# A change to a kernel

A Trainium2 kernel in raw Bass. Each change is traced through the code before it is run; then its result is given, and at the end why.

## The inputs

From the reference program:

~~~python
D_MODEL = 1024
BATCH = 1
SEQ = 256
DEPTH = 2
CHUNK = 64
Q_BLOCK = 128
EPS = 1e-6
NEG_INF = -1e30
GM_WIDTH = 512
GM_GROUPS = 4
GM_CH = GM_WIDTH // GM_GROUPS
GM_SPAN = 128
MLA_HEADS = 4
MLA_Q_RANK = 256
MLA_KV_RANK = 128
MLA_NOPE = 128
MLA_ROPE = 64
MLA_V = 128
ROPE_THETA = 10000.0
DIFF_HEADS = 4
DIFF_HEAD = 64
DIFF_V = 2 * DIFF_HEAD
REL_BUCKETS = 32
REL_MAX_DIST = 128
N_BRANCH = 3
BRANCH_WIDTH = 512
FFN_DENSE = 2816
N_EXPERTS = 8
TOP_K = 2
FFN_EXPERT = 3584
N_DENSE = (DEPTH + 1) // 2
N_MOE = DEPTH // 2
A_COLS = 2 * GM_WIDTH
C_Q_COLS = DIFF_HEADS * 2 * DIFF_HEAD
C_K_COLS = DIFF_HEADS * 2 * DIFF_HEAD
C_V_COLS = DIFF_HEADS * DIFF_V
IN_SIZES = (A_COLS, MLA_Q_RANK, MLA_KV_RANK, MLA_ROPE, C_Q_COLS, C_K_COLS, C_V_COLS)
IN_SPLITS = tuple(int(v) for v in np.cumsum(IN_SIZES)[:-1])
IN_WIDTH = int(sum(IN_SIZES))
kernel_name = 'hybrid_gmlp_mla_diffattn_moe_encoder'
~~~

The reference program's inputs, by name, type and shape:

~~~text
x: float32 [1, 256, 1024]
g_mix: float32 [2, 1024]
w_in: float32 [2, 1024, 3008]
gm_ln_g: float32 [2, 512]
gm_ln_b: float32 [2, 512]
gm_w_s: float32 [2, 4, 128, 128]
gm_b_s: float32 [2, 4, 128]
mla_g_cq: float32 [2, 256]
mla_g_ckv: float32 [2, 128]
mla_w_uq: float32 [2, 256, 768]
mla_w_ukv: float32 [2, 128, 1024]
diff_lq1: float32 [2, 64]
diff_lk1: float32 [2, 64]
diff_lq2: float32 [2, 64]
diff_lk2: float32 [2, 64]
diff_g_sub: float32 [2, 128]
rel_bias: float32 [32, 4]
w_gate: float32 [2, 3, 1024, 1024]
b_gate: float32 [2, 3, 1024]
w_branch: float32 [2, 3, 512, 1024]
w_o: float32 [2, 1024, 1024]
g_ffn: float32 [2, 1024]
ffn_w1: float32 [1, 1024, 2816]
ffn_w3: float32 [1, 1024, 2816]
ffn_w2: float32 [1, 2816, 1024]
moe_router: float32 [1, 1024, 8]
moe_w1: float32 [1, 8, 1024, 3584]
moe_w3: float32 [1, 8, 1024, 3584]
moe_w2: float32 [1, 8, 3584, 1024]
g_final: float32 [1024]
~~~

## The kernel

This version passes the check below. Parts that the changes do not touch are left out, as marked.

~~~python
import math
from contextlib import ExitStack
import concourse.bass as bass
from concourse import mybir
F32 = mybir.dt.float32
F32R = mybir.dt.float32r
I32 = mybir.dt.int32
ALU = mybir.AluOpType
ACT = mybir.ActivationFunctionType
AX = mybir.AxisListType
P = 128
TOKENS, D, DEPTH = 256, 1024, 2
NB = TOKENS // P
# ... lines 14 to 23 left out
FD, FE, NE = 2816, 3584, 8
# ... lines 25 to 28 left out
SLOT = P
EXTRA = 2 * TOKENS // (SLOT + 1)
SLOTS = NE + EXTRA
# ... lines 32 to 34 left out
PLAN = "WLWWL"
LIGHT, CAP = PLAN.count("L") + 1, 64
RANKED = NE - 1
LOOP = len(PLAN)
assert PLAN[0] == "W"
def is_light(s):
    return PLAN[s] == "L"
def lights_before(s):
    return PLAN[:s].count("L")
def wides_before(s):
    return s - (lights_before(s) if isinstance(s, int) else LIGHT - 1)
def slot_row(s):
    if isinstance(s, int) and s < LOOP:
        if is_light(s):
            return SLOT + CAP * lights_before(s)
        return SLOT * wides_before(s) + (CAP * (LIGHT - 1) if s else 0)
# ... lines 51 to 57 stand in the diff
    return min(PAIR, FE - PAIR * p)
def pair_units(p):
    return pair_width(p) // 256
ORDER = [(p, m, q) for p, m in ((0, 0), (0, 1), (1, 0), (1, 1), (0, 2), (2, 0), (2, 1), (1, 2), (3, 0), (3, 1), (2, 2), (3, 2))
         for q in range(pair_units(p))]
UNITS = len(ORDER)
assert UNITS == 42 and pair_width(PAIRS - 1) == 512
def unit_end(p, m):
    return max(n for n, (p2, m2, _) in enumerate(ORDER) if (p2, m2) == (p, m))
TURNS = [10, 10, 19, 19, 31, 31, 37]
TAKEN = [14, 14, 23, 23, 35, 35, 40]
# ... lines 69 to 92 left out
T_IOTA = T_TRI + P
# ... lines 94 to 112 left out
def group_units(g):
    if g >= G_O:
        return [MIX_UNITS - 4 + g - G_O, MIX_UNITS - 2 + g - G_O]
    first = sum(1 if i in G_BRS else 2 for i in range(g))
# ... lines 117 to 133 left out
def nth_use(key):
    at = [k for k, _ in USES].index(key)
    bank = USES[at][1]
    return bank, sum(b == bank for _, b in USES[:at + 1])
def lambda_init(layer):
    return 0.8 - 0.6 * math.exp(-0.3 * layer)
def encoder(nc, ins, out):
    ctx = ExitStack()
    with ctx:
        arena_bytes = 212480
        base = -(-nc.sbuf_base // 512) * 512
        ctx.enter_context(nc.sbuf_tensor("arena", [P, arena_bytes // 4], F32))
# ... lines 146 to 159 left out
        X = keep("X", [P, NB, D])
# ... lines 161 to 176 left out
        eps = keep("eps", [P, 1])
# ... lines 178 to 180 left out
        nrs = keep("nrs", [P, 5, NB])
# ... lines 182 to 264 left out
        Gm = w("Gm", o + 8192, [P, NB, SLOT])
# ... lines 266 to 268 left out
        ysb = at("ysb", over_h + 8192, [SLOT, D])
        hid = at("hid", over_h + 12288, [SLOT, PAIR])
        eahi = at("eahi", over_mask, [P, 8, SLOT], F32R)
        xs = xn[:, 0, :]
        ea32 = at("ea32", over_mask, [P, 8, CAP])
        last32 = at("last32", over_xn + 4096, [P, 4, CAP])
# ... lines 275 to 288 left out
        qS = keep("qS", [P, NB, SLOTS + 1])
# ... lines 290 to 299 left out
        place_of = keep("place_of", [P, RANKED])
        ranks = keep("ranks", [P, RANKED, RANKED])
        by_rank = keep("by_rank", [P, RANKED])
        rank_row = keep("rank_row", [P, RANKED])
        final = keep("final", [P, EXTRA + 1])
# ... lines 305 to 309 left out
        he32 = keep("he32", [P, KD, CAP])
        mark = keep("mark", [P, 1])
# ... lines 312 to 317 left out
        of_last = keep("of_last", [P, 2, NB, RANKED])
        in_last = keep("in_last", [P, 2, NB])
        chosen = keep("chosen", [P, 4, NB])
        rowi = keep("rowi", [P, 2, NB], I32)
        big = [ctx.enter_context(nc.psum_tensor(f"big{i}", [P, 2, 512], F32)) for i in range(2)]
        small = ctx.enter_context(nc.psum_tensor("small", [P, 4, 512], F32))
        def sem(name):
            return ctx.enter_context(nc.semaphore(name))
# ... lines 326 to 412 left out
        first_hehi = sem("first_hehi")
        first_he = sem("first_he")
        routed = sem("routed")
        eraw_in = [sem(f"eraw_in{i}") for i in range(RING)]
        ehi_ready = sem("ehi_ready")
        elo_ready = sem("elo_ready")
        eunit_done = sem("eunit_done")
        g_ready = sem("g_ready")
        zero_ready = sem("zero_ready")
        zeroed = sem("zeroed")
        rows_ready = sem("rows_ready")
# ... lines 424 to 430 stand in the diff
        early_in = sem("early_in")
        early_scaled = sem("early_scaled")
        early_added = sem("early_added")
        gg_ready = sem("gg_ready")
        gather_done = sem("gather_done")
        he_ready = sem("he_ready")
        sil_done = sem("sil_done")
        act_done = sem("act_done")
        ahi_ready = sem("ahi_ready")
        alo_ready = sem("alo_ready")
        hid_turned = sem("hid_turned")
# ... lines 442 to 444 left out
        y_ready = sem("y_ready")
# ... lines 446 to 452 left out
        xs_all = nc.dram_tensor("xs_all", [slot_row(SLOTS) + SLOT, D], F32, kind="Internal")
        y_all = nc.dram_tensor("y_all", [slot_row(SLOTS), D], F32, kind="Internal")
        w_in, w_gate, w_branch, w_o = ins["w_in"], ins["w_gate"], ins["w_branch"], ins["w_o"]
        def mixer_unit(l, u):
            g = next(g for g in range(MIX_GROUPS) if u in group_units(g))
            j = group_units(g).index(u)
# ... lines 459 to 462 left out
            elif g in G_GATES:
                n, half = divmod(G_GATES.index(g), 2)
                src = w_gate[l, n, 512 * j:512 * j + 512, 512 * half:512 * half + 512]
            elif g in G_BRS:
                n, half = divmod(G_BRS.index(g), 2)
# ... lines 468 to 502 left out
        def turn_tiles(t):
            p, half = divmod(t, 2)
            part = slice(4 * half, 4 * half + 4)
# ... lines 506 to 513 left out
        def bc(ap, axis, shape):
            return ap.unsqueeze(axis).to_broadcast(shape)
        block = ctx.enter_context(nc.Block())
        @block.sync
        def _(sp):
            for b in range(NB):
                sp.dma_start(X[:, b, :], ins["x"][0, b * P:(b + 1) * P, :]).then_inc(x_in[b], 16)
# ... lines 521 to 531 left out
            def load_expert(s, e, first=False):
                for n in range(UNITS):
# ... lines 534 to 541 left out
                    src = ins["experts"][bass.ds(e, 1), n, :, :].rearrange("e p n -> p (e n)")
# ... lines 543 to 545 left out
            last = sp.value_load(metai[0:1, SLOTS:SLOTS + 1], min_val=NE - 1, max_val=SLOTS - 1)
            with sp.Fori(1, last + 1) as s:
                e = sp.value_load(metai[0:1, bass.ds(s, 1)], min_val=0, max_val=NE - 1)
# ... lines 549 to 554 left out
        def _(pool):
            pool.dma_start(rb[:, :], ins["rel_bias"]).then_inc(rel_in, 16)
            pool.dma_start(onehot[:, :], ins["onehot"]).then_inc(rel_in, 16)
            def gate_bias(l):
                bank, n = nth_use((l, "WS"))
                for i in range(6):
# ... lines 561 to 566 left out
                    part = slice(512 * (i % 2), 512 * (i % 2) + 512)
# ... lines 568 to 586 left out
            line = bass.AP(bias_line, 0, [[0, P], [1, skew_row]])
# ... lines 588 to 590 left out
            for b, (c, keys) in enumerate(((0, P), (P, TOKENS))):
                src = bass.AP(skew, TOKENS - 1 - b * P, [[skew_row - 1, P], [width, HEADS], [1, keys]])
# ... lines 593 to 597 left out
            for i in range(TABLE_BLOCKS):
                pool.wait_ge(unit_done, MIX_UNITS + 6 + 3 * i // 2)
                r = min(SLOT * i, slot_row(SLOTS))
                pool.dma_start(xs_all[r:r + SLOT, :], zeros[:, :]).then_inc(zeroed, 16)
            for s in range(NE - 1, SLOTS):
                pool.wait_ge(unit_done, MIX_UNITS + 6 + 3 * (s + TABLE_BLOCKS + 1 - NE) // 2)
                done = y_out if s == NE - 1 else zeroed
                pool.dma_start(y_all[slot_row(s):slot_row(s) + SLOT, :], zeros[:, :]).then_inc(done, 16)
            pool.wait_ge(x_ready, 8)
            middle_weights(1)
            gate_bias(1)
            pool.wait_ge(freed[3], nth_use((DEPTH - 1, "MT3"))[1])
            row = ins["g_final"].rearrange("(a d) -> a d", a=1).to_broadcast([P, D])
            pool.dma_start(gfin[:, :], row).then_inc(fin_in, 16)
            for b in range(NB):
                pool.wait_ge(xn_ready[b], 1)
            pool.wait_ge(rows_ready, 1)
            for c in range(2):
                for b in range(NB):
                    pool.indirect_dma_start(xs_all[:, :], bass.IndirectOffsetOnAxis(ap=rowi[:, c, b:b + 1], axis=0),
# ... lines 618 to 624 stand in the diff
            last = pool.value_load(metai[0:1, SLOTS:SLOTS + 1], min_val=NE - 1, max_val=SLOTS - 1)
            def result_waited(s):
                pool.wait_ge(marked, 2 * s - 1)
                pool.wait_ge(he_ready, 2 * s)
                pool.tensor_tensor(mark[:, :], eps[:, :], eps[:, :], ALU.add).then_inc(marked, 1)
                slot_in(s + 1)
                pool.wait_ge(marked, 2 * s)
                pool.wait_ge(y_ready, s)
                pool.tensor_tensor(mark[:, :], eps[:, :], eps[:, :], ALU.add).then_inc(marked, 1)
            for s in range(1, LOOP + 1):
                result_waited(s)
# ... lines 636 to 649 stand in the diff
                c, b = divmod(i, NB)
                if i:
                    pool.wait_ge(early_added, i)
                pool.indirect_dma_start(ysb[:, :], None, y_all[:, :],
                                        bass.IndirectOffsetOnAxis(ap=rowi[:, c, b:b + 1], axis=0)).then_inc(early_in, 16)
                pool.wait_ge(early_in, 16 * (i + 1))
                pool.tensor_scalar(ysb[:, :], ysb[:, :], chosen[:, 2 + c, b:b + 1], None, ALU.mult).then_inc(early_scaled, 1)
                pool.wait_ge(early_scaled, i + 1)
                pool.tensor_tensor(X[:, b, :], X[:, b, :], ysb[:, :], ALU.add).then_inc(early_added, 1)
        LQK_LOADS = 4
        MIX_LOADS = 5
        BLOCK_COLS = ((0, P), (P, TOKENS))
        def norm_place(n, k):
            if n == 2:
                return (big[1][:, k // 2, :] if k < 4 else small[:, 2 * (k // 2) - 4, :])[:, 256 * (k % 2):256 * (k % 2) + 256]
# ... lines 665 to 667 left out
        def first_place(k):
            t = (small[:, 3, :], small[:, 2, :], small[:, 1, :], big[1][:, 0, :])[k // 2]
            return t[:, SLOT * (k % 2):SLOT * (k % 2) + SLOT]
        def gather_place(i, k):
            return big[i][:, 1, SLOT * k:SLOT * k + SLOT]
# ... lines 673 to 675 left out
        def _(act):
# ... lines 677 to 692 left out
            def squares_of(n):
                for half in range(2):
                    for b in range(NB if n else 1):
                        if n:
                            act.wait_ge(x_ready, 4 * n - 4 + 2 * half + b + 1)
                        part = slice(512 * half, 512 * half + 512)
                        i = act.activation(xn[:, b, part], X[:, b, part], ACT.Square,
                                           accum_out=nss[:, n, half, b:b + 1])
                i.then_inc(ss_ready, 1)
            def deviation(n):
                act.wait_ge(var_ready, n + 1)
                act.activation(nsd[:, n, :], nvar[:, n, :], ACT.Sqrt, scale=1.0 / D, bias=eps[:, :]).then_inc(sd_ready, 1)
            def norm(n, gain, u):
                if n == 0:
                    act.activation(warm[:, 0:1], eps[:, :], ACT.Sqrt)
# ... lines 708 to 738 left out
            def mixer(l):
# ... lines 740 to 743 left out
                act.activation(flat2(qdT[:, :, :]), flat2(big[0][:, :, :]), ACT.Copy).then_inc(qd_ready, 1)
# ... lines 745 to 747 left out
                for b in range(NB):
                    i = act.activation(csb[:, b, :], big[0][:, b, 0:CW], ACT.Copy, scale=nrs[:, 2 * l, b:b + 1])
# ... lines 750 to 758 left out
                for b in range(NB):
                    i = act.activation(vsb[:, b, :], big[0][:, b, :], ACT.Gelu_apprx_tanh, scale=nrs[:, 2 * l, b:b + 1],
# ... lines 761 to 764 left out
                for b in range(NB):
                    i = act.activation(usb[:, b, :], big[1][:, b, :], ACT.Gelu_apprx_tanh, scale=nrs[:, 2 * l, b:b + 1])
# ... lines 767 to 864 left out
            def gathered(s, i):
                act.wait_ge(gather_done, 2 * (s - 1) + i + 1)
# ... lines 867 to 870 left out
            def outputs(s):
                act.wait_ge(eunit_done, UNITS * s + UNITS)
                if isinstance(s, int) and is_light(s):
                    act.activation(ysb[:, 0:512], small[:, 0, :], ACT.Copy).then_inc(y_ready, 1)
                else:
                    act.activation(ysb[:, :], flat2(small[0:SLOT, 0:2, :]), ACT.Copy).then_inc(y_ready, 1)
            def turned(s, t):
                act.wait_ge(hid_turned, HE * wides_before(s) + t + 1)
                hi, _ = turn_tiles(t)
                act.activation(hi.rearrange("p a n -> p (a n)"), small[:, turn_bank(t), :], ACT.Copy).then_inc(ahi_ready, 1)
            def slot(s, first=False):
                for n in range(UNITS):
# ... lines 883 to 894 left out
                    if n == 3 and not first:
                        act.wait_ge(y_out, 16 * s)
                        outputs(s - 1)
                    for p in range(PAIRS):
                        if n == unit_end(p, 0) + 4:
                            act.wait_ge(eunit_done, UNITS * s + unit_end(p, 0) + 1)
                            if p:
                                act.wait_ge(hid_turned, HE * wides_before(s) + 2 * p)
# ... lines 903 to 916 left out
            def light_slot(s, i, final=False):
                for n in range(UNITS):
                    if n == 3:
                        act.wait_ge(y_out, 16 * s)
# ... lines 921 to 956 left out
            act.activation(nsd[:, 3, :], nvar[:, 3, :], ACT.Sqrt, scale=1.0 / D, bias=eps[:, :]).then_inc(sd_ready, 1)
# ... lines 958 to 960 left out
            for b in range(NB):
                act.activation(xn[:, b, :], X[:, b, :], ACT.Copy, scale=nrs[:, 3, b:b + 1]).then_inc(xn_ready[b], 1)
# ... lines 963 to 974 left out
            last = act.value_load(metai[0:1, SLOTS:SLOTS + 1], min_val=NE - 1, max_val=SLOTS - 1)
# ... lines 976 to 979 left out
            act.wait_ge(eunit_done, UNITS * last + UNITS)
            act.activation(ysb[:, 0:512], small[:, 0, :], ACT.Copy).then_inc(y_half, 1)
            act.activation(warm[:, 4:5], eps[:, :], ACT.Sqrt)
            def last_scale(b):
                act.wait_ge(var_ready, 4 + b + 1)
                act.activation(nsd[:, 4, b:b + 1], nvar[:, 4, b:b + 1], ACT.Sqrt, scale=1.0 / D,
                               bias=eps[:, :]).then_inc(sd_ready, 1)
# ... lines 987 to 1000 left out
        def _(dve):
            steps = [0]
            def own(ins):
                steps[0] += 1
                ins.then_inc(dve_step, 1)
                dve.wait_ge(dve_step, steps[0])
# ... lines 1007 to 1024 left out
            def norm_scale(n):
                dve.wait_ge(sd_ready, n + 1)
                dve.reciprocal(nrs[:, n, :], nsd[:, n, :]).then_inc(rs_ready, 1)
# ... lines 1028 to 1084 left out
            def unit_lo(s, n):
                dve.wait_ge(ehi_ready, UNITS * wides_before(s) + n + 1)
# ... lines 1087 to 1096 left out
            def mixer(l):
                u0 = l * LAYER0_UNITS
                norm(2 * l, R_MIX + KD * l, u0)
                if l == 0:
                    split_to(0)
                    dve.wait_ge(bias_made, 1)
                    dve.tensor_copy(tv[:, :], big[1][0:HEADS, 0, 0:2 * TOKENS - 1]).then_inc(bias_taken, 1)
# ... lines 1104 to 1118 left out
                dve.tensor_tensor(kdT[:, :, :], flat2(big[1][:, :, :]).rearrange("p (h n) -> p h n", h=HEADS),
                                  bc(rsb, 1, [P, HEADS, TOKENS]), ALU.mult).then_inc(kd_ready, 1)
# ... lines 1121 to 1136 left out
                if l:
                    dve.wait_ge(zeroed, 16 * (TABLE_BLOCKS + SLOTS - NE))
                    dve.wait_ge(y_out, 16)
# ... lines 1140 to 1181 left out
                dve.tensor_tensor(vsb[:, :, :], vsb[:, :, :], bc(lnb[:, :], 1, [P, NB, GM]), ALU.add).then_inc(v_ready, 1)
# ... lines 1183 to 1278 left out
                dve.tensor_tensor(o3, o3, bc(st[:, 7, :], 2, [P, NB * HEADS, P]), ALU.mult).then_inc(odn_ready, 1)
# ... lines 1280 to 1309 left out
                def add(b, g):
# ... lines 1311 to 1315 left out
                    dve.tensor_tensor(part, part, big[g % 2][:, b, :], ALU.add).then_inc(x_ready, 1)
# ... lines 1317 to 1335 left out
            def dense():
                norm(1, R_FFN, MIX_UNITS)
                scale_taken(1)
                for f in range(FSTEPS):
# ... lines 1340 to 1344 left out
                    dve.tensor_tensor(fsil[:, 0:nt, :], flat2(big[0][:, :, :])[:, 0:n].rearrange("p (t n) -> p t n", t=nt),
                                      bc(rsb, 1, [P, nt, TOKENS]), ALU.mult).then_inc(fz_ready, 1)
# ... lines 1347 to 1368 left out
            dve.memset(eps[:, :], EPS).then_inc(eps_ready, 1)
# ... lines 1370 to 1379 left out
            dve.tensor_copy(lgT[:, :], big[0][0:NE, 0, 0:TOKENS]).then_inc(lgt_ready, 1)
# ... lines 1381 to 1387 left out
            own(dve.tensor_tensor(p2, other, mine, ALU.is_equal))
            own(dve.tensor_tensor(p2, p2, low, ALU.mult))
            own(dve.tensor_tensor(p1, p1, p2, ALU.add))
            own(dve.tensor_reduce(rank[:, :, :], p1, AX.X, ALU.add))
            dve.tensor_scalar(sel[:, :, :], rank[:, :, :], 2.0, None, ALU.is_lt).then_inc(sel_ready, 1)
            own(dve.tensor_reduce(lmax[:, :], lg[:, :, :], AX.X, ALU.max, negate=True))
            norm_scale(3)
            dve.tensor_tensor(lmax[:, :], lmax[:, :], nrs[:, 3, :], ALU.mult).then_inc(lmax_ready, 1)
# ... lines 1396 to 1398 left out
            own(dve.tensor_scalar(qS[:, :, 0:NE], pos[:, :, :], -1.0, None, ALU.add))
            iota = tab[:, T_IOTA:T_IOTA + SLOT]
            def picked():
                for b in range(NB):
                    i = dve.tensor_scalar(Gm[:, b, :], iota, qS[:, b, 0:1], nrs[:, 3, b:b + 1], ALU.is_equal, ALU.mult)
                i.then_inc(g_ready, 1)
            def gated():
                for j, part in enumerate((qS, gS)):
                    i = dve.tensor_tensor(of_last[:, j, :, :], part[:, :, 1:NE], bc(ranks[:, LIGHT - 1, :], 1, [P, NB, RANKED]),
                                          ALU.mult)
                own(i)
                own(dve.tensor_reduce(in_last[:, :, :], of_last[:, :, :, :], AX.X, ALU.add))
                for b in range(NB):
                    for half in range(2):
                        i = dve.tensor_scalar(Gg[:, b, CAP * half:CAP * half + CAP], iota[:, 0:CAP], in_last[:, 0, b:b + 1],
                                              in_last[:, 1, b:b + 1], ALU.is_equal, ALU.mult)
                i.then_inc(gg_ready, 1)
            def gathered(s, i):
                dve.wait_ge(hehi_ready, 2 * (wides_before(s) - 1) + i + 1)
# ... lines 1418 to 1422 left out
            def gate_values():
# ... lines 1424 to 1426 left out
                own(dve.tensor_reduce(lsum[:, :], ex[:, :, :], AX.X, ALU.add))
# ... lines 1428 to 1431 left out
            def ranked():
                dve.wait_ge(counts_read, 1)
                others = counts[:, 1:NE]
                shape = [P, RANKED, RANKED]
                less, even = (t[:, 0, 0:RANKED * RANKED].rearrange("p (e f) -> p e f", e=RANKED) for t in (pair, pair2))
                before = tab[:, T_LOW:T_LOW + NE * NE].rearrange("p (e f) -> p e f", e=NE)[:, 1:NE, 1:NE]
                dve.tensor_tensor(less, bc(others, 1, shape), bc(others, 2, shape), ALU.is_lt)
                own(dve.tensor_tensor(even, bc(others, 1, shape), bc(others, 2, shape), ALU.is_equal))
                own(dve.tensor_tensor(even, even, before, ALU.mult))
                own(dve.tensor_tensor(less, less, even, ALU.add))
                own(dve.tensor_reduce(place_of[:, :], less, AX.X, ALU.add))
                dve.tensor_scalar(room[:, 1:NE], place_of[:, :], float(LIGHT), float(CAP - SLOT), ALU.is_lt, ALU.mult)
                own(dve.tensor_tensor(ranks[:, :, :], bc(place_of[:, :], 1, shape), bc(tab[:, T_IOTA:T_IOTA + RANKED], 2, shape),
                                      ALU.is_equal))
                dve.tensor_scalar(room[:, 1:NE], room[:, 1:NE], float(SLOT), None, ALU.add)
                own(dve.tensor_tensor(even, ranks[:, :, :], bc(tab[:, T_EID + 1:T_EID + NE], 1, shape), ALU.mult))
                own(dve.tensor_reduce(by_rank[:, :], even, AX.X, ALU.add))
                for i in range(1, LOOP):
                    dve.tensor_copy(meta[:, i:i + 1], by_rank[:, rank_of_slot(i):rank_of_slot(i) + 1])
                dve.tensor_copy(meta[:, LOOP:NE - 1], by_rank[:, RANKED - (NE - 1 - LOOP):RANKED])
            def extra_slots():
                own(dve.tensor_tensor(need[:, :], counts[:, :], room[:, :], ALU.is_gt))
                dve.tensor_reduce(meta[:, SLOTS:SLOTS + 1], need[:, :], AX.X, ALU.add)
                own(dve.tensor_tensor(mm[:, :, :], tab[:, T_TRIM:T_TRIM + NM * NM].rearrange("p (m n) -> p m n", n=NM),
                                      bc(need[:, :], 1, [P, NM, NM]), ALU.mult))
                dve.tensor_scalar(meta[:, SLOTS:SLOTS + 1], meta[:, SLOTS:SLOTS + 1], float(NE - 1), None, ALU.add)
                own(dve.tensor_reduce(idx[:, :], mm[:, :, :], AX.X, ALU.add))
                for i in range(EXTRA):
                    d = dve.scalar_tensor_tensor(pick[:, i, :], idx[:, :], float(i), need[:, :], ALU.is_equal, ALU.mult)
                own(d)
                own(dve.tensor_tensor(tmp[:, :, :], pick[:, :, :], bc(tab[:, T_EID:T_EID + NM], 1, [P, EXTRA, NM]), ALU.mult))
                own(dve.tensor_reduce(meta[:, NE - 1:SLOTS - 1], tmp[:, :, :], AX.X, ALU.add))
                own(dve.tensor_scalar(final[:, :], tab[:, T_IOTA + NE - 1:T_IOTA + SLOTS], meta[:, SLOTS:SLOTS + 1],
                                      by_rank[:, LIGHT - 1:LIGHT], ALU.is_equal, ALU.mult))
                dve.tensor_tensor(meta[:, NE - 1:SLOTS], meta[:, NE - 1:SLOTS], final[:, :], ALU.add)
                own(dve.tensor_scalar(rank_row[:, LIGHT - 1:LIGHT], meta[:, SLOTS:SLOTS + 1], float(SLOT),
                                      float(slot_row(SLOTS) - SLOT * SLOTS), ALU.mult, ALU.add))
            def extra_places():
                for b in range(NB):
                    i = dve.tensor_tensor(qm[:, b, :], qS[:, b, 0:NE], room[:, :], ALU.subtract)
                own(i)
                for j, part in enumerate((qm[:, :, :], gS[:, :, 0:NE])):
                    for b in range(NB):
                        i = dve.tensor_tensor(tmp2[:, j, b, :, :], pick[:, :, :], bc(part[:, b, :], 1, [P, EXTRA, NM]), ALU.mult)
                own(i)
                dve.tensor_reduce(qS[:, :, NE:SLOTS], tmp2[:, 0, :, :, :], AX.X, ALU.add)
                own(dve.tensor_reduce(gS[:, :, NE:SLOTS], tmp2[:, 1, :, :, :], AX.X, ALU.add))
                dve.tensor_copy(metai[:, :], meta[:, :]).then_inc(routed, 1)
            def destinations():
                places = qS[:, :, 0:NE]
                shape = [P, RANKED, RANKED]
                rows = pair[:, 0, 0:RANKED * RANKED].rearrange("p (e r) -> p e r", e=RANKED)
                own(dve.tensor_tensor(rows, ranks[:, :, :].rearrange("p r e -> p e r"), bc(rank_row[:, :], 1, shape), ALU.mult))
                own(dve.tensor_reduce(row0[:, 1:NE], rows, AX.X, ALU.add))
                dve.tensor_scalar(shift[:, :], idx[:, :], float(SLOT), float(slot_row(NE - 1)), ALU.mult, ALU.add)
                own(dve.tensor_tensor(over[:, :, :], places, bc(room[:, :], 1, [P, NB, NE]), ALU.is_ge))
                own(dve.tensor_tensor(shift[:, :], shift[:, :], room[:, :], ALU.subtract))
                dve.tensor_tensor(placed[:, :, :], places, bc(row0[:, :], 1, [P, NB, NE]), ALU.add)
                own(dve.tensor_tensor(shift[:, :], shift[:, :], row0[:, :], ALU.subtract))
                own(dve.tensor_tensor(over[:, :, :], over[:, :, :], bc(shift[:, :], 1, [P, NB, NE]), ALU.mult))
                own(dve.tensor_tensor(over[:, :, :], over[:, :, :], placed[:, :, :], ALU.add))
                for c in range(2):
                    dve.scalar_tensor_tensor(mine_t[:, c, :, :], rank[:, :, :], float(c), over[:, :, :],
                                             ALU.is_equal, ALU.mult)
                    i = dve.scalar_tensor_tensor(mine_t[:, 2 + c, :, :], rank[:, :, :], float(c), gS[:, :, 0:NE],
                                                 ALU.is_equal, ALU.mult)
                own(i)
                own(dve.tensor_reduce(chosen[:, :, :], mine_t[:, :, :, :], AX.X, ALU.add))
# ... lines 1500 to 1510 left out
            def turned(s, t):
                dve.wait_ge(ahi_ready, HE * wides_before(s) + t + 1)
# ... lines 1513 to 1515 left out
            def slot(s, first=False):
                for n in range(UNITS):
# ... lines 1518 to 1530 left out
                    for p in range(PAIRS):
                        if n == unit_end(p, 1) + 3:
                            dve.wait_ge(eunit_done, UNITS * s + unit_end(p, 1) + 1)
                            dve.wait_ge(sil_done, PAIRS * s + p + 1)
                            cols = slice(0, pair_width(p))
                            dve.tensor_tensor(hid[:, cols], hid[:, cols], flat2(big[1][0:SLOT, :, :])[:, cols],
# ... lines 1537 to 1540 left out
                    if n in HE_TAKEN:
                        if isinstance(s, int) and is_light(s + 1):
                            light_gathered(s + 1, HE_TAKEN.index(n))
                        elif isinstance(s, int):
                            gathered(s + 1, HE_TAKEN.index(n))
                        else:
                            light_gathered(s + 1, HE_TAKEN.index(n), SLOT)
                            gathered(s + 1, HE_TAKEN.index(n))
            def light_gathered(s, i, width=CAP):
                if width == CAP:
                    dve.wait_ge(gather_done, 2 * (s - 1) + i + 1)
                else:
                    dve.wait_ge(hehi_ready, 2 * (wides_before(s) - 1) + i + 1)
                src = big[i][:, 1, 0:4 * width].rearrange("p (k t) -> p k t", k=4)[:, :, 0:CAP]
                gain = pcol[:, G_ROUTE + 4 * i:G_ROUTE + 4 * i + 4]
# ... lines 1556 to 1563 stand in the diff
                            dve.wait_ge(sil_done, PAIRS * s + p + 1)
                            cols = slice(0, light_width(p))
                            dve.tensor_tensor(hid[:, cols], hid[:, cols], big[1][:, 0, cols], ALU.mult).then_inc(act_done, 1)
                    if n in HE_TAKEN and not final:
                        to_light = s + 1 < LOOP and is_light(s + 1)
                        if to_light:
                            dve.wait_ge(eunit_done, UNITS * s + unit_end(PAIRS - 1, 1) + 1)
                        (light_gathered if to_light else gathered)(s + 1, HE_TAKEN.index(n))
            slot(0, first=True)
            for s in range(1, LOOP):
                (light_slot if is_light(s) else slot)(s)
            dve.wait_ge(routed, 1)
            last = dve.value_load(metai[0:1, SLOTS:SLOTS + 1], min_val=NE - 1, max_val=SLOTS - 1)
            with dve.Fori(LOOP, last) as s:
                slot(s)
            light_slot(last, final=True)
# ... lines 1580 to 1584 left out
            for i in range(4):
                b, half = divmod(i, 2)
                dve.wait_ge(spread_done, i + 1)
                part = X[:, b, 512 * half:512 * half + 512]
                dve.tensor_tensor(part, part, big[half][:, b, :], ALU.add).then_inc(spread_added, 1)
# ... lines 1590 to 1592 left out
            for b in range(NB):
                dve.wait_ge(sd_ready, 4 + b + 1)
                own(dve.reciprocal(nrs[:, 4, b:b + 1], nsd[:, 4, b:b + 1]))
                if b == 0:
                    last_sum(1)
                for part in (slice(0, 512), slice(512, 1024)):
                    dve.scalar_tensor_tensor(xn[:, b, part], X[:, b, part], nrs[:, 4, b:b + 1], gfin[:, part], ALU.mult,
                                             ALU.mult).then_inc(x_ready, 1)
        @block.tensor
        def _(pe):
# ... lines 1603 to 1608 left out
            def token_unit(u, outs, ahi, alo, k0, first, last, tell=False, between=None):
# ... lines 1610 to 1614 left out
                def low(b):
                    for k in range(kt):
                        i = with_low(outs[b][:, 0:cols], ahi[:, k0 + k, b * P:b * P + P], wlo[u % RAW][:, k, 0:cols],
                                     last and k == kt - 1)
# ... lines 1619 to 1635 left out
            def token_pair(us, outs, ahi, alo, k0, between):
                for b in range(NB):
                    for half, u in enumerate(us):
# ... lines 1639 to 1641 left out
                        rows = slice(b * P, b * P + P)
                        pe.wait_ge(hi_ready, u + 1)
                        for k in range(kt):
                            with_high(outs[half][b][:, 0:cols], ahi[:, k0 + k, rows], alo[:, k0 + k, rows],
                                      whi[u % HI][:, k, 0:cols], False)
                        pe.wait_ge(lo_ready, u + 1)
                        for k in range(kt):
                            i = with_low(outs[half][b][:, 0:cols], ahi[:, k0 + k, rows], wlo[u % RAW][:, k, 0:cols], k == kt - 1)
                        i.then_inc((first_block, unit_done)[b], 1)
            def feature_unit(u, pr, ahi, alo, k0, first, last, lows=None, between=None):
                _, kt, cols = units[u]
                def place(n):
                    return big[pr][:, n // 2, 256 * (n % 2):256 * (n % 2) + 256]
# ... lines 1655 to 1670 left out
                for n in range(cols // P):
                    for k in range(kt):
                        i = pe.matmul(place(n), wlo[u % RAW][:, k, n * P:n * P + P], ahi[:, k0 + k, :], start=False,
                                      stop=last and k == kt - 1, skip_group_check=True)
# ... lines 1675 to 1679 left out
            def tokens(l, g, after=None):
                for j in range(2):
                    if j and after is not None:
                        after()
                    token_unit(l * LAYER0_UNITS + last_unit(g) - 1 + j, [big[g % 2][:, b, :] for b in range(NB)],
                               hhi, hlo, 4 * j, j == 0, j == 1)
            def branch(l, i, between=None):
                token_unit(l * LAYER0_UNITS + last_unit(G_BRS[i]), [big[G_BRS[i] % 2][:, b, :] for b in range(NB)],
# ... lines 1688 to 1704 left out
            def half_turned(n, half):
                for b in range(NB):
                    pe.wait_ge(x_ready, 4 * n - 4 + 2 * half + b + 1)
                    for k in range(4 * half, 4 * half + 4):
                        i = turn(norm_place(n, k)[:, P * b:P * b + P], X[:, b, k * P:k * P + P])
                        if b and k % 2:
                            i.then_inc(norm_turned, 1)
            def scale_turned(n):
                pe.wait_ge(rs_ready, n + 1)
                for b in range(NB):
                    i = turn(small[:, 3, P * b:P * b + P], nrs[:, n, b:b + 1].to_broadcast([P, P]))
# ... lines 1716 to 1766 left out
            def mixer(l):
# ... lines 1768 to 1900 left out
                for j in range(2):
                    if j and l:
                        wait_out(l, "MT2", "MT3")
                        token_pair([LAYER0_UNITS + group_units(g)[1] for g in (G_O, G_O + 1)],
                                   [[big[half][:, b, :] for b in range(NB)] for half in range(2)], hhi, hlo, 4,
                                   lambda: tokens_turned(0))
                        continue
                    for g in (G_O, G_O + 1):
# ... lines 1909 to 1913 left out
                        token_unit(l * LAYER0_UNITS + group_units(g)[j], [big[g % 2][:, b, :] for b in range(NB)],
# ... lines 1915 to 1961 left out
            def slot(s, first=False):
                for n in range(UNITS):
# ... lines 1964 to 1971 left out
                    if m == 2:
                        pe.wait_ge(alo_ready, HE * wides_before(s) + (HE if p == PAIRS - 1 else 2 * p + 1 + q // 2))
                        if n == unit_end(0, 2) - 3 and not first:
                            pe.wait_ge(y_ready, s)
                        elif n == unit_end(0, 2) - 3:
                            pe.wait_ge(counts_read, 1)
                    pe.wait_ge(ehi_ready, UNITS * wides_before(s) + n + 1)
                    hi, lo = unit_view(ehi[HI_OF[n]], n), unit_view(elo[n % RING], n)
                    halves = range(pair_width(p) // 512 if m < 2 else 2)
                    out = big[m] if m < 2 else small
                    xhi, xlo = (hehi, helo) if m < 2 else hidden_tiles(p)
                    first_t, last_t = (0, KD - 1) if m < 2 else (0 if p == 0 else -1, tiles * q + tiles - 1 if n == UNITS - 1 else -1)
                    def high(half, k):
                        t = tiles * q + k
                        cols = slice(512 * half, 512 * half + 512)
                        return with_high(out[0:SLOT, half, :], xhi[:, t, :], xlo[:, t, :], hi[:, k, cols], t == first_t)
                    def low(half, k):
                        t = tiles * q + k
                        cols = slice(512 * half, 512 * half + 512)
# ... lines 1991 to 1994 left out
                    pe.wait_ge(elo_ready, UNITS * wides_before(s) + n + 1)
# ... lines 1996 to 2005 left out
                    for t in range(HE):
                        if n != TURNS[t]:
                            continue
                        pe.wait_ge(act_done, PAIRS * s + t // 2 + 1)
                        if t == 4 and first:
                            pe.wait_ge(gt_ready, 1)
                        if t == HE - 1:
                            pe.wait_ge(alo_ready, HE * wides_before(s) + HE - 1)
                        for k in range(4):
                            c = 512 * (t % 2) + k * P
                            i = turn(small[:, turn_bank(t), SLOT * k:SLOT * k + SLOT], hid[:, c:c + P], SLOT)
                        i.then_inc(hid_turned, 1)
# ... lines 2018 to 2024 stand in the diff
                    i.then_inc(gather_done, 1)
            def light_slot(s, i, final=False):
                for n in range(UNITS):
                    p, m, q = ORDER[n]
                    if n == 0:
                        pe.wait_ge(he_ready, 2 * s)
                    if m < 2 and q == 0 and p:
                        pe.wait_ge((sil_done, act_done)[m], PAIRS * s + p)
                    if m == 2:
                        pe.wait_ge(light_taken, PAIRS * i + p + 1)
                        if p == 0 and q == 0:
                            pe.wait_ge(y_ready, s)
# ... lines 2037 to 2040 left out
                    out, x32 = (big[m][:, 0, :], he32) if m < 2 else (small[:, 0, :], light_tiles(p))
                    def products(k, stop):
                        t = tiles * q + k
                        start = t == 0 and (m < 2 or p == 0)
                        for side in range(2):
                            d = pe.matmul(out[CAP * side:CAP * side + CAP, 0:cols], x32[:, t, :],
# ... lines 2047 to 2057 left out
                    if n == GATHERED and not final:
                        gather(s + 1, CAP if s + 1 < LOOP and is_light(s + 1) else SLOT)
            pe.wait_ge(g_ready, 1)
            for k in range(KD):
                for b in range(NB):
                    i = pe.matmul(first_place(k), X[:, b, k * P:k * P + P], Gm[:, b, :], start=b == 0, stop=b == NB - 1)
# ... lines 2064 to 2066 left out
            for s in range(1, LOOP):
                if is_light(s):
                    light_slot(s, lights_before(s))
# ... lines 2070 to 2072 left out
            last = pe.value_load(metai[0:1, SLOTS:SLOTS + 1], min_val=NE - 1, max_val=SLOTS - 1)
            with pe.Fori(LOOP, last) as s:
                slot(s)
            light_slot(last, LIGHT - 1, final=True)
            for b in range(NB):
                pe.wait_ge(y_half, 1)
                for half in range(2):
                    rows = slice(CAP * half, CAP * half + CAP)
                    pe.matmul(big[half][:, b, :], GT[rows, b, :], ysb[rows, 0:512],
# ... lines 2082 to 2111 left out
COLUMNS = ("g_mix", "g_ffn", "mla_g_cq", "mla_g_ckv", "diff_g_sub", "gm_b_s")
# ... lines 2113 to 2116 left out
def expert_units(w1, w3, w2):
    import numpy as np
    out = np.empty((NE, UNITS, P, 2048), np.float32)
    for n, (p, m, q) in enumerate(ORDER):
        if m < 2:
            rows = D // pair_units(p)
            block = (w1, w3)[m][0, :, rows * q:rows * q + rows, PAIR * p:PAIR * p + pair_width(p)]
# ... lines 2124 to 2129 left out
def kernel(**inputs):
# ... lines 2131 to 2135 left out
    rows = np.concatenate([np.reshape(inputs[name], (-1, P)) for name in COLUMNS])
    assert rows.shape == (ROWS, P)
    arrays["columns"] = np.ascontiguousarray(rows.T)
# ... lines 2139 to 2145 left out
~~~

## The check

Each version is built for the chip and then run in the instruction-level simulator with its race detector on. The run must end, and the outputs must be finite and agree with the reference within bounds. A version can fail by a data race, a semaphore race, a deadlock, NaN or inf, wrong values, a read of memory that it has not written, or a refusal by the build. The simulator fills memory that was never written with NaN and refuses most reads of bytes that still belong to an earlier tile.

## Change 1, to the kernel above

~~~diff
--- before.py
+++ after.py
@@ -51,7 +51,10 @@
     return s * SLOT - (SLOT - CAP) * (LIGHT - 1)
 TABLE_BLOCKS = -(-(slot_row(SLOTS) + SLOT) // SLOT)
 def rank_of_slot(s):
-    return lights_before(s) if is_light(s) else LIGHT + wides_before(s) - 1
+    return lights_before(s) if s < LOOP and is_light(s) else LIGHT + wides_before(s) - 1
+DIRECT = tuple(s + 1 for s in range(LOOP) if is_light(s) and not (s + 1 < LOOP and is_light(s + 1)))
+def reads_before(s):
+    return s - (sum(d <= s for d in DIRECT) if isinstance(s, int) and s < LOOP else len(DIRECT))
 PAIRS = 4
 PAIR = 1024
 def pair_width(p):
@@ -424,7 +427,7 @@
         scattered = sem("scattered")
         xs_in = sem("xs_in")
         y_out = sem("y_out")
-        y_left = sem("y_left")
+        picked_ready = sem("picked_ready")
         light_turned = sem("light_turned")
         light_taken = sem("light_taken")
         marked = sem("marked")
@@ -618,7 +621,10 @@
                                             xn[:, b, :], None).then_inc(scattered, 16)
             pool.wait_ge(scattered, 16 * 2 * NB)
             def slot_in(s):
-                pool.dma_start(xs, xs_all[bass.ds(slot_row(s), SLOT), :]).then_inc(xs_in, 16)
+                if isinstance(s, int) and s in DIRECT:
+                    return
+                n = CAP if isinstance(s, int) and s < LOOP and is_light(s) else SLOT
+                pool.dma_start(xs[0:n, :], xs_all[bass.ds(slot_row(s), n), :]).then_inc(xs_in, 16)
             slot_in(1)
             pool.tensor_tensor(mark[:, :], eps[:, :], eps[:, :], ALU.add).then_inc(marked, 1)
             pool.wait_ge(routed, 1)
@@ -636,14 +642,15 @@
                 if not is_light(s - 1):
                     pool.dma_start(y_all[slot_row(s - 1):slot_row(s - 1) + SLOT, :], ysb[:, :]).then_inc(y_out, 16)
                     continue
-                rows = slice(slot_row(s - 1), slot_row(s - 1) + CAP)
-                pool.dma_start(y_all[rows, 0:512], ysb[0:CAP, 0:512]).then_inc(y_left, 16)
-                pool.wait_ge(y_left, 16 * lights_before(s))
-                pool.dma_start(y_all[rows, 512:1024], ysb[CAP:P, 0:512]).then_inc(y_out, 16)
-            with pool.Fori(LOOP + 1, last + 1) as s:
+                rows = y_all[slot_row(s - 1):slot_row(s - 1) + CAP, :].rearrange("t (h c) -> h t c", h=2)
+                pool.dma_start(rows, ysb[:, 0:512].rearrange("(h t) c -> h t c", h=2)).then_inc(y_out, 16)
+            with pool.Fori(LOOP + 1, last) as s:
                 result_waited(s)
                 pool.dma_start(y_all[bass.ds(slot_row(s - 1), SLOT), :], ysb[:, :]).then_inc(y_out, 16)
-            pool.wait_ge(marked, 2 * last + 1)
+            pool.wait_ge(y_ready, last)
+            pool.tensor_tensor(mark[:, :], eps[:, :], eps[:, :], ALU.add).then_inc(marked, 1)
+            pool.dma_start(y_all[bass.ds(slot_row(last - 1), SLOT), :], ysb[:, :]).then_inc(y_out, 16)
+            pool.wait_ge(marked, 2 * last)
             pool.wait_ge(y_out, 16 * (last + 1))
             pool.tensor_tensor(mark[:, :], eps[:, :], eps[:, :], ALU.add).then_inc(marked, 1)
             for i in range(2 * NB):
@@ -1556,8 +1563,17 @@
                 d = dve.tensor_tensor(he32[:, 4 * i:4 * i + 4, :], src, bc(gain, 2, [P, 4, CAP]), ALU.mult)
                 if width == CAP:
                     d.then_inc(he_ready, 1)
+            def picked_by_rank(s):
+                own(dve.tensor_tensor(of_last[:, 0, :, :], qS[:, :, 1:NE], bc(ranks[:, rank_of_slot(s), :], 1, [P, NB, RANKED]),
+                                      ALU.mult))
+                own(dve.tensor_reduce(in_last[:, 0, :], of_last[:, 0, :, :], AX.X, ALU.add))
+                for b in range(NB):
+                    i = dve.tensor_scalar(Gm[:, b, :], iota, in_last[:, 0, b:b + 1], nrs[:, 3, b:b + 1], ALU.is_equal, ALU.mult)
+                i.then_inc(picked_ready, 1)
             def light_slot(s, final=False):
                 for n in range(UNITS):
+                    if n == 0 and s + 1 in DIRECT and not final:
+                        picked_by_rank(s + 1)
                     for p in range(PAIRS):
                         if n == unit_end(p, 1):
                             dve.wait_ge(eunit_done, UNITS * s + n + 1)
@@ -2018,7 +2034,17 @@
                     if n == GATHERED:
                         gather(s + 1, CAP if isinstance(s, int) and is_light(s + 1) else SLOT)
             def gather(s, rows):
-                pe.wait_ge(xs_in, 16 * s)
+                if isinstance(s, int) and s in DIRECT:
+                    pe.wait_ge(picked_ready, DIRECT.index(s) + 1)
+                    for j in range(2):
+                        for k in range(4):
+                            for b in range(NB):
+                                f = (4 * j + k) * P
+                                i = pe.matmul(big[j][:, 1, SLOT * k:SLOT * k + SLOT], X[:, b, f:f + P], Gm[:, b, :], start=b == 0,
+                                              stop=b == NB - 1)
+                        i.then_inc(gather_done, 1)
+                    return
+                pe.wait_ge(xs_in, 16 * reads_before(s))
                 for j in range(2):
                     for k in range(4):
                         i = turn(big[j][:, 1, rows * k:rows * k + rows], xs[0:rows, (4 * j + k) * P:(4 * j + k + 1) * P], rows)
~~~

### Trace

1. The hunks, in order.
 - `rank_of_slot` is made legal for s >= LOOP. `DIRECT` and `reads_before` are new.
 - Semaphore `y_left` goes and `picked_ready` comes.
 - `slot_in` skips DIRECT slots and reads CAP rows for light ones. It touches `xs`, `xs_all`, `xs_in`.
 - The light result leaves in one DMA instead of two (`ysb`, `y_all`, `y_out`).
 - The Pool loop ends at `last`. A written-out tail replaces its last trip (`y_ready`, `mark`, `marked`, `y_out`).
 - DVE gains `picked_by_rank` (`of_last`, `in_last`, `Gm`), called at n == 0 of a light slot.
 - PE `gather` gains a matmul form into `big[j][:, 1, :]` and a new `xs_in` count.

2. Constants. PLAN "WLWWL" gives LIGHT = 3, LOOP = 5, EXTRA = 512 // 129 = 3, SLOTS = 11. Lights are 1 and 4, so DIRECT = (2, 5). `rank_of_slot(2)` = 3 + 1 - 1 = 3. `rank_of_slot(5)` = 3 + 3 - 1 = 5, and `meta[:, LOOP:NE - 1]` is `by_rank[:, 5:7]`, so slot 5 is indeed rank 5. Slot 3 has rank 4 and slot 6 rank 6. Because `last` >= 7, slot 5 is never the final light slot.

3. Do the `xs_in` counts agree? Pool reads slots 1, 3, 4, 6, 7, and so on. PE waits 16*1 for slot 1, 16*2 for slot 3, 16*3 for slot 4, 16*4 for slot 6 (6 - 2). They agree. The read for slot 3 follows `he_ready >= 4`, so the transposes of slot 1 are over. The read for slot 4 follows `he_ready >= 6`. The read for slot 6 is issued in trip 5 after `he_ready >= 10`, later than the reads of slot 4's rows. The light transposes use `xs[0:64]`, exactly the 64 rows that arrived. The last trip of `Fori(LOOP + 1, last)` is last - 1, which reads slot `last`, the last one PE gathers. With last = 7 there is one trip.

4. Does the direct gather give the same values? `ranks[:, r, e]` is one where expert e has place r, so `in_last[:, 0, b]` is the token's place in that expert, or -1. `Gm` is one-hot times `nrs[:, 3]`, and `X.T @ Gm` is the normalized row in feature-major form, as `first_place` receives it. Columns 128*k fill the same bank as the old transposes of width SLOT. Each k group starts and stops before the next starts, so clearing the bank's written bits costs nothing. X is changed by Pool only after the direct gathers. The values agree.

5. Is `Gm` ordered? DVE writes it and increments `picked_ready`. PE waits 1 for slot 2 and 2 for slot 5. The rewrite for slot 5 comes after DVE has gone through `gathered(2, ...)`, which waits `hehi_ready`, behind `gather_done` 4. The old readers are finished. RAW from `of_last` to `in_last` to `Gm` is covered by `own`. What else lies at `o + 8192` during the slots is left out, so no fault is taken from it.

6. `gather_done` still rises by two per slot and `he_ready` too, so the waits `2 * (s - 1) + i + 1` hold. In the light slot the products write bank 0 of `big[m]` and the gather writes bank 1, as before.

7. The light output. `ysb[:, 0:512].rearrange("(h t) c -> h t c", h=2)` has steps of 64 partitions, one partition, one element. The Trainium skill's page on DMA bandwidth and descriptors warns that an SBUF-side pattern with a later dim that steps whole partitions builds and then mis-addresses on the chip. Here h and t together are one run of 128 partitions, so a lowering that merges them leaves `[row, 128], [1, 512]` with the same element order. Which form the builder emits is not in the printed lines. The intended mapping is right: h = 0 to columns 0:512, h = 1 to 512:1024. This stays a risk, not a finding. One `y_out` increment per slot remains, and ACT's `y_out >= 16 * s` lets only one result be in flight.

8. The Pool tail. `marked` rises to 1 after `slot_in(1)`, then by two in each trip 1 to last - 1, giving 2*last - 1. The new op makes 2*last, and `pool.wait_ge(marked, 2 * last)` is met. `y_out` reaches 16 * (last + 1): one zeroing plus results 0 to last - 1. No deadlock. `slot_row(last - 1)` is in bounds.

9. Is each write of `mark` ordered after the previous one? In `result_waited(s)` the first write follows `wait_ge(marked, 2 * s - 1)` and the second follows `wait_ge(marked, 2 * s)`. With last = 7, trip 6 ends with a write that brings the total to 13, then the DMA of slot 5's result. The tail then has `pool.wait_ge(y_ready, last)` and writes `mark` again. The old code met `wait_ge(marked, 13)` first, at the head of `result_waited(7)`. That wait is gone.

10. Does `y_ready >= 7` order it indirectly? ACT's seventh increment follows `y_out >= 16 * 7`, met by the DMA issued after the write. That DMA waits on no `marked` value after the write, so the chain shows that the write was issued, not that it completed. The skill's GPSIMD page says that consecutive Pool instructions are not a barrier between Q7 cores and that completion gates only what waits on the semaphore. Each core does rewrite its own partitions here, so on the chip the bytes would come out the same. A detector that goes by semaphores still sees two writes of `mark` with nothing between them. Everywhere else Pool waits `marked` before rewriting it, and ACT's throwaway writes use separate columns, `warm[:, 0:1]` and `warm[:, 4:5]`. Both fit such writes needing an order.

11. Weighing. Slot counts, ranks, gather values and `Gm` order close. Two items stay open: the unordered rewrite of `mark` in the tail, present on every schedule, and the partition-stepping DMA view of `ysb`, whose lowering is unseen. The DMA view would be met earlier but may well merge cleanly. The dropped `marked` wait is in plain code. The forecast is a reported data race on `mark`, with moderate confidence, since same-engine FIFO order might be accepted by the detector.

Verdict before the run: it fails with a data race (chance of passing: 42 in 100).

### Result

The version was refused by the build.

~~~text
AssertionError: Cannot rearrange SBTensorHandle or PSumTensorHandle across different partitions
  line 2169, in kernel: encoder(nc, aps, out)
  line 557, in encoder: @block.gpsimd
  line 646, in _: pool.dma_start(rows, ysb[:, 0:512].rearrange("(h t) c -> h t c", h=2)).then_inc(y_out, 16)
~~~

## Why change 1 failed

Another version passed the same check. Against the failing version (the hunks that bear on the fault; 2 others are left out):

~~~diff
--- before.py
+++ after.py
@@ -427,6 +427,7 @@
         scattered = sem("scattered")
         xs_in = sem("xs_in")
         y_out = sem("y_out")
+        y_left = sem("y_left")
         picked_ready = sem("picked_ready")
         light_turned = sem("light_turned")
         light_taken = sem("light_taken")
@@ -642,15 +646,18 @@
                 if not is_light(s - 1):
                     pool.dma_start(y_all[slot_row(s - 1):slot_row(s - 1) + SLOT, :], ysb[:, :]).then_inc(y_out, 16)
                     continue
-                rows = y_all[slot_row(s - 1):slot_row(s - 1) + CAP, :].rearrange("t (h c) -> h t c", h=2)
-                pool.dma_start(rows, ysb[:, 0:512].rearrange("(h t) c -> h t c", h=2)).then_inc(y_out, 16)
+                rows = slice(slot_row(s - 1), slot_row(s - 1) + CAP)
+                pool.dma_start(y_all[rows, 0:512], ysb[0:CAP, 0:512]).then_inc(y_left, 16)
+                pool.wait_ge(y_left, 16 * lights_before(s))
+                pool.dma_start(y_all[rows, 512:1024], ysb[CAP:P, 0:512]).then_inc(y_out, 16)
             with pool.Fori(LOOP + 1, last) as s:
                 result_waited(s)
                 pool.dma_start(y_all[bass.ds(slot_row(s - 1), SLOT), :], ysb[:, :]).then_inc(y_out, 16)
+            pool.wait_ge(marked, 2 * last + 1)
             pool.wait_ge(y_ready, last)
             pool.tensor_tensor(mark[:, :], eps[:, :], eps[:, :], ALU.add).then_inc(marked, 1)
             pool.dma_start(y_all[bass.ds(slot_row(last - 1), SLOT), :], ysb[:, :]).then_inc(y_out, 16)
-            pool.wait_ge(marked, 2 * last)
+            pool.wait_ge(marked, 2 * last + 2)
             pool.wait_ge(y_out, 16 * (last + 1))
             pool.tensor_tensor(mark[:, :], eps[:, :], eps[:, :], ALU.add).then_inc(marked, 1)
             for i in range(2 * NB):
~~~

The failing call is `ysb[:, 0:512].rearrange("(h t) c -> h t c", h=2)`. `ysb` is an SBUF tensor, and SLOT = 128 makes its first dim 128 partitions. With h=2 that dim is split into h of 2 and t of 64, so t becomes a later dim that steps one partition. The builder's `rearrange` refuses this: "Cannot rearrange SBTensorHandle or PSumTensorHandle across different partitions". It happens while the Pool block is traced, at the first light result (slot 1, sent in trip s = 2), before any program exists. The `rearrange` on `y_all` is a different one: it splits the columns, "t (h c)", of a DRAM tensor, which the message does not name.

The rule that decides is the message's. The Trainium skill's SBUF page agrees with it, since partitions come from dim 0 alone. Its DMA page says that an SBUF view whose later dim steps partitions "Builds and runs but mis-addresses", so message and page differ on whether this view builds.

The passing version goes back to plain slices: `ysb[0:CAP, 0:512]` to columns 0:512 with `y_left`, a wait on `16 * lights_before(s)`, then `ysb[CAP:P, 0:512]` to columns 512:1024 with `y_out`. Each operand has its partitions in dim 0 only. This cures the cause and silences nothing.

On a chip. The build refuses this version, so no program exists and nothing reaches a chip.

The trace in hindsight. Step 7 reached the line and quoted the right warning, then called it "a risk, not a finding". It assumed that the builder would accept the view and perhaps merge h and t into one run of 128 partitions. The printed call already showed an SBUF operand, a grouped first axis "(h t)" and h=2; the step had to settle whether the new operand was legal, and it settled only the element order.

Step 11 ranked the `mark` rewrite first because its code was visible, although a build check comes before any run. Steps 9 and 10 concern a race that was not run in this version. They rightly noted that nothing waits on `marked` between the last trip's write and the tail's write. The passing version has `pool.wait_ge(marked, 2 * last + 1)` before the tail's write, so it lacks that gap; whether the detector would have reported the gap is not shown.

To carry over. When a change merges two SBUF DMAs by rearranging the tile, check whether the pattern splits or moves the partition axis. If a later dim of an `SBTensorHandle` or `PSumTensorHandle` then steps partitions, expect the builder to refuse the `rearrange`, even where the elements would come out in the intended order.
